# A change to a kernel

A Trainium2 kernel in Tile. Each change is traced through the code before it is run; then its result is given, and at the end why.

## The inputs

From the reference program:

~~~python
D_MODEL = 1024
BATCH = 1
SEQ = 512
DEPTH = 2
GRID_W = 64
CTX_LEN = 256
CONV_W = 512
CONV_K = 31
CONV_GROUPS = 8
RWKV_W = D_MODEL - CONV_W
HEAD = 64
N_HEADS = RWKV_W // HEAD
DECAY_RANK = 64
ICLR_RANK = 64
GATE_RANK = 160
SHIFT_K = 3
CONV_IN = 2 * CONV_W
RWKV_IN = 3 * RWKV_W + DECAY_RANK + ICLR_RANK + GATE_RANK
IN_COLS = CONV_IN + RWKV_IN
D_FF = -(-8 * D_MODEL // (3 * 256)) * 256
RMS_EPS = 1e-6
LN_EPS = 1e-5
GN_EPS = 64e-5
DECAY_SCALE = 0.606531
DEPTH_2 = 1
HEAD_DIM = 64
GQA_HEADS = 8
GQA_KV_HEADS = 2
GQA_GROUP = GQA_HEADS // GQA_KV_HEADS
DIFF_HEADS = 4
DIFF_V_DIM = 2 * HEAD_DIM
MIX_WIDTH = GQA_HEADS * HEAD_DIM + DIFF_HEADS * DIFF_V_DIM
A_Q_COLS = GQA_HEADS * HEAD_DIM
A_KV_COLS = GQA_KV_HEADS * HEAD_DIM
B_QK_COLS = DIFF_HEADS * 2 * HEAD_DIM
B_V_COLS = DIFF_HEADS * DIFF_V_DIM
QKV_COLS = A_Q_COLS + 2 * A_KV_COLS + 2 * B_QK_COLS + B_V_COLS
Q_BLOCK = 128
ROPE_THETA = 10000.0
N_EXPERTS = 32
TOP_K = 4
D_FF_2 = D_MODEL
SWIGLU_LIMIT = 7.0
def setup_inputs(seed=0):
    out = dict(first_inputs(seed))
    for name, value in second_inputs(seed + 1).items():
        if name != "x":
            out[name + "_2"] = value
    return out
def setup_inputs(seed=0):
    import zlib
    import numpy as np
    out = dict(_drawn_inputs(seed))
    spreads = {}
    factors = {'norm1_g': 3.325,
     'norm2_g': 4.054,
     'conv_b': 4.714,
     'cnorm_g': 6.199,
     'cnorm_b': 6.209,
     'decay_up': 3.767,
     'gn_g': 7.01,
     'gn_b': 6.611,
     'g_attn_2': 4.298,
     'gqa_q_norm_2': 8.0,
     'gqa_k_norm_2': 8.0,
     'diff_lambda_2': 2.799,
     'diff_subln_2': 3.944,
     'b_router_2': 17.981,
     'b_in_2': 8.0,
     'b_out_2': 25.687,
     'g_ffn_2': 2.785}
    for name, (base, spread) in spreads.items():
        noise = np.random.default_rng([zlib.crc32(name.encode()), seed]).standard_normal(out[name].shape)
        drawn = base * np.exp(spread * noise) if base else spread * noise
        out[name] = __import__('jax').numpy.asarray(drawn.astype(out[name].dtype))
    for name, factor in factors.items():
        out[name] = (out[name] * factor).astype(out[name].dtype)
    return out
~~~

## The kernel

This version passes the check below. Parts that the changes do not touch are left out, as marked.

~~~python
import math
from contextlib import ExitStack
import numpy as np
import concourse.bass as bass
from concourse import mybir
F32 = mybir.dt.float32
F32R = mybir.dt.float32r
I32 = mybir.dt.int32
U32 = mybir.dt.uint32
BF16 = mybir.dt.bfloat16
AF = mybir.ActivationFunctionType
ALU = mybir.AluOpType
# ... lines 13 to 15 left out
NX, NCX, NT = 512, 256, 768
# ... lines 17 to 98 left out
def consts2():
    C = {}
# ... lines 101 to 108 left out
    P = np.zeros((128, 128), f32)
    for c in range(128):
        if (c % 32) < 16:
            P[c + 16, c] = -1.0
        else:
            P[c - 16, c] = 1.0
    C["rot"] = P
    return flat(C)
def consts3():
    C = {}
# ... lines 119 to 137 left out
    C = {}
# ... lines 139 to 154 left out
AH = 2
# ... lines 156 to 159 left out
        self.K, self.n = K, n
        self.st = K.pss.tile([128, 512], F32, name="st")
        K.T.matmul(self.st[:, :n], K.zero, K.ones[:, :n], start=True, stop=False)
    def add(self, x, tl, c0=0, scale=1.0):
        K, n = self.K, tl[-1] + 128
# ... lines 165 to 170 left out
        K, n = self.K, self.n
# ... lines 172 to 178 left out
class Kern:
    def __init__(self, tc, A, pvat, out, dbg=None):
        self.tw, self.narrow = NT, False
        self.tc, self.nc, self.A, self.at, self.out = tc, tc.nc, A, pvat, out
        self.dbg_out = dbg or {}
        self.V, self.S, self.G, self.T = tc.nc.vector, tc.nc.scalar, tc.nc.gpsimd, tc.nc.tensor
# ... lines 185 to 199 left out
    def t3(self, name, dt=F32, cols=None):
        cols = cols or self.tw
        if cols > NT and not self.th:
# ... lines 203 to 207 left out
    def act(self, name, cols=NT):
# ... lines 209 to 214 left out
    def ps(self, name, th=None):
        if self.moe_ps:
            return self.ptp.tile([128, 512], F32, name=name, tag="tpx", bufs=2)
        th = self.th if th is None else th
        th = self.psh.get(th, th)
        return self.ppm.get(th, self.pp).tile([128, 512], F32, name=name, tag="d" + th, bufs=self.np[th])
    def rsqrt(self, t, n, name):
        V = self.V
        h = self.small("rs_h", n, I32)
        V.tensor_scalar(h, t.bitcast(I32), 1, None, op0=ALU.logical_shift_right)
# ... lines 225 to 237 left out
    def hilo(self, name, full, cols=NT, scale=1.0, lo=None):
        hi = self.act(name + "h", cols)[:, :cols]
        lo = (self.act(name + "l", cols) if lo is None else lo)[:, :cols]
        self.S.activation(hi, full, AF.Copy, scale=scale)
        if scale == 1.0:
            self.V.tensor_tensor(lo, full, hi.bitcast(F32), ALU.subtract)
        else:
            self.V.scalar_tensor_tensor(lo, full, scale, hi.bitcast(F32), op0=ALU.mult, op1=ALU.subtract)
        return hi, lo
    def raw(self):
        if self.spare:
            return self.spare.pop()
        return self.pw.tile([128, self.ada_w], F32, name="wraw", bufs=self.nw)
    def wload(self, src, cols=1024, pin=False):
# ... lines 252 to 255 left out
        hi = self.pw.tile([128, 1024], F32R, name="whi", bufs=self.nhl)[:, :cols]
        lo = self.pw.tile([128, 1024], F32R, name="wlo", bufs=self.nhl)[:, :cols]
        self.S.copy(hi, raw)
        i = self.V.tensor_tensor(lo, raw, hi.bitcast(F32), ALU.subtract)
        if pin:
            self.pin(i)
        return hi, lo
# ... lines 263 to 276 left out
    def flush(self, g, mid=None):
# ... lines 278 to 280 left out
        P = [[self.ps("dps")[:m, :n] for _, n in segs] for _, _, segs, _, m in q[:g]]
        for k in range(8):
            for _ in range(1 if k < 7 else 99):
                next(part, None)
            for (_, act, segs, _, m), (wh, wl), p in zip(q, W, P):
                h, l = act[k]
                w0, w1 = wh[:, k * m:(k + 1) * m], wl[:, k * m:(k + 1) * m]
                for ps, (o, n) in zip(p, segs):
# ... lines 289 to 291 left out
        for (_, _, segs, done, _), p in zip(q, P):
            for si, (seg, ps) in enumerate(zip(segs, p)):
# ... lines 294 to 305 left out
    def ada(self, w, cs, bname, mod, groups, pth=None):
        for g in groups:
            ps = self.ps("adaps", pth)
            for k in range(8):
                for hf in range(2048 // self.ada_w):
                    raw = self.raw()[:, :self.ada_w]
                    o = g * 2048 + hf * self.ada_w
                    self.nc.sync.dma_start(raw, w[k * 128:(k + 1) * 128, o:o + self.ada_w])
                    for j in range(self.ada_w // 512):
                        q = self.ada_w // 512 * hf + j
# ... lines 316 to 336 left out
        st = self.ps(name + "st")
# ... lines 338 to 362 left out
    def normmod(self, tiles, segs, a, b, name, streams=None, full=False, dst=None, bcs=None, ahead=False):
# ... lines 364 to 367 left out
        def low(k):
            h, l = out[k]
            self.pin(self.V.tensor_tensor(l, ts[k], h.bitcast(F32), ALU.subtract))
# ... lines 371 to 403 left out
    def normmod2(self, tiles, ms, g, a, b):
        V, S, T = self.V, self.S, self.T
# ... lines 406 to 410 left out
        m2 = self.small("n2b", 4)
        V.tensor_tensor(m2, r1, r1, ALU.mult)
        V.tensor_tensor(m2, m2, ms[:, 4:8], ALU.mult)
        V.tensor_scalar(m2, m2, 1e-6, None, op0=ALU.add)
        r2 = self.rsqrt(m2, 4, "n3")
# ... lines 416 to 437 left out
    def gn_center(self, t, segs, name, pin=False):
        for o, n in segs:
            ps = self.ps(name + "mu")[:, :n]
            self.T.matmul(ps, self.bmean, t[:, o:o + n], start=True, stop=True)
            i = self.V.tensor_tensor(t[:, o:o + n], t[:, o:o + n], ps, ALU.subtract)
# ... lines 443 to 447 left out
        st = self.ps(name + "st")
# ... lines 449 to 468 left out
        V = self.V
# ... lines 470 to 502 left out
    def scan_in(self, l, hp, kvs, kt=None, rt=None, kk=None):
        V, S, G, T, nc = self.V, self.S, self.G, self.T, self.nc
        c_out = l == 0
        nr = NT if c_out else NX
# ... lines 507 to 522 left out
        if kt is None:
            kt, rt, kk = (self.ph.tile([128, NT], F32, name="kr", tag="kr", bufs=3) for _ in range(3))
            nc.sync.dma_start(kk, kvs[6 * hp + 3])
            nc.sync.dma_start(rt[:, :nr], kvs[6 * hp + 2][:, :nr])
            nc.sync.dma_start(kt, kvs[6 * hp])
        S.copy(uh, raw)
        V.tensor_tensor(ul[0:64], raw[0:64, 0:256], uh[0:64, 0:256].bitcast(F32), ALU.subtract)
        V.tensor_tensor(ul[64:128], raw[64:128, 256:512], uh[64:128, 256:512].bitcast(F32), ALU.subtract)
        u3 = lambda t: t.rearrange("p (u t) -> p u t", t=64)
        kt3, rt3, kk3 = u3(kt), u3(rt), u3(kk)
        hk = self.hk[l]
        fs = ph.tile([128, 24], F32, name="fs", bufs=3)
        for d in range(2):
# ... lines 536 to 538 left out
            D = slice(128 * d, 128 * d + 128)
            D2 = slice(256 + 128 * d, 384 + 128 * d)
# ... lines 541 to 551 left out
            for b in range(3):
                B = slice(256 * b, 256 * b + 256)
# ... lines 554 to 558 left out
            V.tensor_tensor(a_, end, mid, ALU.subtract)
# ... lines 560 to 568 left out
            V.tensor_tensor(Fu, Fu, md[:, :, None].to_broadcast([128, 12, 64]), ALU.subtract)
            V.tensor_tensor(thw, F, thw, ALU.subtract)
            Er, sr, Ea, sa = (F, 1.0, thw, 1.0) if d == 0 else (thw, -1.0, F, -1.0)
            Er3, Ea3 = u3(Er), u3(Ea)
            for b in order[d]:
                U, ar = slice(4 * b, 4 * b + 4), AR[d, b]
# ... lines 575 to 584 left out
            V.tensor_tensor(t1, t1, kt, ALU.mult)
            V.tensor_tensor(tha, tha, kk, ALU.mult)
            for b in order[d]:
                U, bk = slice(4 * b, 4 * b + 4), BK[d, b]
                V.tensor_tensor(bk[:, :, 0:64], u3(tha)[:, U], u3(Eb)[:, U], ALU.mult)
                V.tensor_tensor(bk[:, :, 64:128], u3(t1)[:, U], u3(Eb)[:, U], ALU.mult)
            for q, b in enumerate(order[d]):
# ... lines 592 to 595 left out
                for i in range(4):
                    for s in range(2):
                        R = slice(64 * s, 64 * s + 64)
                        m, n = (bk, ar) if d == 0 else (ar, bk)
                        T.matmul(ps[R, o + i * 64:o + i * 64 + 64], m[R, i, 0:64], n[R, i, 0:64], start=True, stop=True)
                pz = ps[:, o:o + 256].rearrange("p (u c) -> p u c", c=64)
                for s in range(2):
                    L = slice(8 * b + 4 * s, 8 * b + 4 * s + 4)
# ... lines 604 to 608 left out
    def scan_inv(self, inv=None):
        V, S, G, T = self.V, self.S, self.G, self.T
# ... lines 611 to 615 left out
        V.transpose(out=yt, in_=zt)
# ... lines 617 to 620 left out
        for j in range(31):
# ... lines 622 to 625 left out
            V.tensor_tensor(O3[:, j + 1:32, 0:j + 1], O3[:, j + 1:32, 0:j + 1], prv, ALU.subtract)
        G1, G2 = (t.rearrange("p (l x) -> p l x", x=32) for t in (gt, yt))
        V.transpose(out=G1.rearrange("p l x -> p x l"), in_=O)
        V.transpose(out=G2.rearrange("p l x -> p x l"), in_=O3.rearrange("p i k -> p k i"))
        return G1, G2
    def scan_x(self, off, G1, G2):
        V, S, G, T = self.V, self.S, self.G, self.T
        X = self.X
        m1 = off
        for g in range(2):
            L = range(16 * g, 16 if g == 0 else 24)
            ps = self.ps("m1", "c")
            for e in L:
                C = slice((e % 16) * 32, (e % 16) * 32 + 32)
# ... lines 640 to 643 left out
            for P in (slice(32, 64), slice(96, 128)):
                S.copy(m1[P, L[0]:L[0] + len(L)].rearrange("p l x -> p (l x)"), ps[P, :32 * len(L)])
        ps = self.ps("xp", "c")
        for e in range(24):
            b, s, i = e // 8, e // 4 % 2, e % 4
            C = slice((4 * b + i) * 32, (4 * b + i) * 32 + 32)
# ... lines 650 to 654 left out
        for s in range(2):
            P = slice(64 * s, 64 * s + 32)
            S.activation(X[0][P, :, 32:64], px[P], AF.Copy, scale=-1.0)
            P = slice(64 * s + 32, 64 * s + 64)
            S.activation(X[1][P, :, 0:32], px[P], AF.Copy, scale=-1.0)
# ... lines 660 to 665 left out
    def scan_pre(self, l, hp, H):
        V, S, G, T, ph = self.V, self.S, self.G, self.T, self.ph
# ... lines 668 to 673 left out
        def early(q, d):
# ... lines 675 to 678 left out
            hv = (slice(0, 64), slice(64, 128))
# ... lines 680 to 684 left out
            for i in range(4):
                for h in range(2):
                    for s, R in enumerate(hv):
                        c = h ^ s
                        if c == 0 or w == 128:
                            o = 64 * (1 - c)
                            T.matmul(pss[s][64 * (1 - c):128 - 64 * c, i * 128 + 64 * c:i * 128 + w],
                                     bk[R, i, o:o + 64], ar[R, i, 64 * c:w], start=True, stop=True)
# ... lines 693 to 706 left out
            for i in range(4):
                for R in hv:
                    T.matmul(ps[R, i * 64:i * 64 + 64], ar[R, i, 0:64], ident[R, R], start=True, stop=True)
# ... lines 710 to 719 left out
        def late(q, d):
# ... lines 721 to 725 left out
            for i in range(4):
                for s in range(2):
                    R = slice(64 * s, 64 * s + 64)
                    T.matmul(ps[R, i * 128:i * 128 + 128], X[d][R, 4 * b + i], r[R, i], start=True, stop=True)
# ... lines 730 to 740 left out
            for i in range(4):
                j = i if d == 0 else 3 - i
                for s in range(2):
                    R = slice(64 * s, 64 * s + 64)
                    T.matmul(ps[R, j * 64:j * 64 + 64], kd[:, s, i, 0:64], uv[:, i, s, 64:128], start=True, stop=True)
                    if full:
                        T.matmul(ps[R, 256 + i * 64:256 + i * 64 + 64], uv[:, i, s, 64:128], kd[:, s, i, 64:128],
# ... lines 748 to 762 left out
        if hp < 3:
            y = ph.tile([128, NT], F32, name="y", bufs=2)
        else:
            y = self.ylast = self.pws.tile([128, NT], F32, name="ylast", tag="as")
        fc = ph.tile([128, 12, 2, 64], F32, name="fc", bufs=1)
        ls = [late(*t) for t in todo]
# ... lines 769 to 778 left out
        V, T, ph = self.V, self.T, self.ph
# ... lines 780 to 814 left out
    def scan_out(self, l, hp, y, kvs, segs, out=None):
        V, S, G, T = self.V, self.S, self.G, self.T
# ... lines 817 to 831 left out
        for (o, w), b in zip(segs, bc):
# ... lines 833 to 845 left out
    def token_terms(self, l, hp, kt, vt, rt, kvs, segs):
        V, S, G, T, nc = self.V, self.S, self.G, self.T, self.nc
        n = sum(w for _, w in segs)
        kk = self.kk_norm(l, hp, kt)
        nc.scalar.dma_start(kvs[6 * hp + 3], kk)
        vm = self.t3("vtok")
        for (o, w) in SEGS:
            ps = self.ps("vtp")
            for c in range(0, w, 128):
                T.transpose(ps[:, c:c + 128], vt[:, o + c:o + c + 128], self.cst("ident"))
# ... lines 856 to 860 left out
        G.tensor_tensor(rk[:, :n], rt[:, :n], kt[:, :n], ALU.mult)
# ... lines 862 to 866 left out
        for (o, w) in segs:
            ps = self.ps("bon")[:, :w]
            T.matmul(ps, bm, rk[:, o:o + w], start=True, stop=True)
            V.tensor_tensor(rk[:, o:o + w], ps, vt[:, o:o + w], ALU.mult)
# ... lines 871 to 877 left out
    def kk_norm(self, l, hp, kt):
        kr = self.ph2.tile([128, NT], F32, name="kk", bufs=1)
        self.V.tensor_scalar(kr, kt, self.pv(f"k_k{l}", hp), None, op0=ALU.mult)
# ... lines 881 to 883 left out
        for (o, n), b in zip(SEGS, bc):
# ... lines 885 to 887 left out
        V, S, G = self.V, self.S, self.G
# ... lines 889 to 909 left out
    def conv_taps(self, l, ci, z, segs, pool):
        V, S, G = self.V, self.S, self.G
# ... lines 912 to 916 left out
        for (o, n), zo in zip(segs, (0, 542)):
# ... lines 918 to 929 left out
    def conv_norm(self, l, ci, tiles, segs, mixd):
        V, S = self.V, self.S
        acc, sq, rb = tiles
        if sq is None:
            self.th = "c"
            sq, rb = (self.t3(t) if ci == 3 else self.ph2.tile([128, 832], F32, name=t, tag="tz", bufs=2)[:, :NT] for t in ("csq", "crb"))
# ... lines 936 to 940 left out
        for (o, w), b in zip(segs, bc):
# ... lines 942 to 950 left out
    def project(self, l, kvs, mixd, zd, lw):
        V, S, G, T, nc = self.V, self.S, self.G, self.T, self.nc
# ... lines 953 to 955 left out
        wa = self.wi_tile(l, 12, SEGS, "wa", self.ph2.tile([128, NT], F32, name="kvr", bufs=5))
# ... lines 957 to 961 left out
        V.tensor_tensor(self.ws[64:128], wa[0:64], self.ws[0:64].bitcast(F32), ALU.subtract)
        S.copy(self.as_[64:128], wa[64:128])
        V.tensor_tensor(self.as_[0:64], wa[64:128], self.as_[64:128].bitcast(F32), ALU.subtract)
# ... lines 965 to 968 left out
        for j in range(2):
            m = 128 if j == 0 else 32
            g = self.wi_tile(l, 13 + j, segs, f"sg{j}", self.ph2.tile([128, NT], F32, name=f"sg{j}", bufs=1))
# ... lines 972 to 974 left out
        for hp in range(4):
            kvr = []
            for j, (mt, w) in enumerate(((4 + hp, NT), (8 + hp, NT), (hp, n))):
                t = self.wi_tile(l, mt, SEGS if j < 2 else segs, "kvr", self.ph2.tile([128, NT], F32, name="kvr", bufs=5))
# ... lines 979 to 983 left out
            if hp == 0:
                open_e(self, lw)
                self.th = "e"
                H = self.scan_in(l, 0, kvs, kvr[0], kvr[2], kk)
# ... lines 988 to 1000 left out
    def conv_diag(self, l, ci, zd, segs, steps):
        V, S, G, T = self.V, self.S, self.G, self.T
# ... lines 1003 to 1010 left out
        nx = steps * 2 // 3 if len(segs) == 2 else steps
        groups = []
        for si, m in ((0, nx), (1, steps - nx)):
            cuts = [31 * g // m for g in range(m + 1)] if m else [0]
            groups += [(si, range(a, b)) for a, b in zip(cuts, cuts[1:])]
        if len(segs) == 2:
            groups = [groups[g // 3 * 2 + g % 3] if g % 3 < 2 else groups[nx + g // 3] for g in range(steps)]
# ... lines 1018 to 1031 left out
    def scans(self, l, kvs, mixd, zd, H, g, filler):
# ... lines 1033 to 1044 left out
        for hp in range(4):
# ... lines 1046 to 1052 left out
            R = next(pre)
            self.th = "c"
            y = self.scan_run(l, hp, R)
# ... lines 1056 to 1075 left out
    def mixer_out(self, l, kvs, mixd, mod, spill):
        V, nc = self.V, self.nc
        segs = SEGS if l == 0 else SEGS[:1]
        n = sum(w for _, w in segs)
        xt = [self.px.tile([128, NT if l == 0 else 512], F32, name="x", bufs=8) for _ in range(8)]
        act = []
        lo6 = self.act("mxl")
        def mix():
# ... lines 1084 to 1095 left out
        def last():
            out = []
            steps, more = self.scan_out(l, 3, self.ylast, kvs, segs, out), True
            while more:
                self.psh = {"": "g"}
                more = next(steps, "end") is None
# ... lines 1102 to 1104 left out
            y, lo = out[0], self.pws.tile([128, NT], F32R, name="as")
            self.S.copy(self.ws[:, :n], y[:, :n])
            V.tensor_tensor(lo[:, :n], y[:, :n], self.ws[:, :n].bitcast(F32), ALU.subtract)
            act.append((self.ws[:, :n], lo[:, :n]))
        tl = [o + t for o, w in segs for t in range(0, w, 128)]
        st = Stat(self, len(tl))
# ... lines 1111 to 1122 left out
        self.flush(g, mix)
# ... lines 1124 to 1127 left out
        V, S = self.V, self.S
# ... lines 1129 to 1180 left out
        V, G, T = self.V, self.G, self.T
        ps = self.ps(name + "rot")
# ... lines 1183 to 1187 left out
    def head_norm(self, t, segs, g):
# ... lines 1189 to 1192 left out
        for (o, w), b in zip(segs, bc):
# ... lines 1194 to 1202 left out
    def qkv(self, xt, ms, mod):
        V, S, G, T, nc = self.V, self.S, self.G, self.T, self.nc
# ... lines 1205 to 1210 left out
        self.k = [pq.tile([128, NT], F32, name=f"k{i}") for i in range(5)]
        self.vt = pq.tile([128, 6, 640], F32, name="vtok")
# ... lines 1213 to 1218 left out
        def val_post(vv, i, t0, ntile):
# ... lines 1220 to 1222 left out
            S.copy(self.vt[:, t0:t0 + ntile, i * 128:(i + 1) * 128],
# ... lines 1224 to 1255 left out
                self.rope(raw, dst, "q")
                if i < 8:
                    xb(i)
                    nc.sync.dma_start(self.xbs[i], xt[i][:, :512])
            return first, then
        def val(act, segs, i, t0, ntile):
            return (lambda: val_dense(act, segs, i)), (lambda vv: val_post(vv, i, t0, ntile))
        self.xbs = self.pd.tile([8, 128, 512], F32, name="xbs")
        piped([ctx_k(i) for i in range(5)])
        hx, xb = self.normmod2(xt, ms, self.pv("final_g"), a1, b1)
        piped([val(hc, cs, i, 4, 2) for i in range(5)])
        piped([lat(i) for i in range(13)] + [val(hx, xs, i, 0, 4) for i in range(5)])
    def lambda_col(self):
        V, S, T, nc = self.V, self.S, self.T, self.nc
        l = self.pc.tile([1, 256], F32, name="lamr")
        nc.sync.dma_start(l, self.A["lam"])
        pr = self.pc.tile([1, 64], F32, name="lamp")
        s = self.pc.tile([1, 4], F32, name="lams")
        for i in range(2):
            V.scalar_tensor_tensor(pr, l[:, 128 * i:128 * i + 64], 1.0, l[:, 128 * i + 64:128 * i + 128],
                                   op0=ALU.mult, op1=ALU.mult, accum_out=s[:, i:i + 1])
        S.activation(s[:, 0:2], s[:, 0:2], AF.Exp)
        V.tensor_tensor(s[:, 2:3], s[:, 1:2], s[:, 0:1], ALU.subtract)
        V.tensor_scalar(s[:, 2:3], s[:, 2:3], -0.2, None, op0=ALU.add)
        ps = self.ps("lam")
        T.matmul(ps[:, 0:1], self.ones[0:1, :], s[:, 2:3], start=True, stop=True)
        c = self.pc.tile([128, 1], F32, name="lamc")
# ... lines 1283 to 1289 stand in the diff
                self.S.activation(t[R, s], q[R], AF.Copy, scale=-0.125)
            else:
                self.G.tensor_scalar(t[R, s], q[R], -0.125, None, op0=ALU.mult)
# ... lines 1293 to 1300 stand in the diff
            C(first)(t[R, s], k[R])
            C(False)(t[N, s], k[R])
            for P in (R, N):
                self.V.tensor_tensor(lo[P, s], k[R], t[R, s].bitcast(F32), ALU.subtract)
        return t, lo
    def softmax(self, q, k, s, qt):
        V, S, T = self.V, self.S, self.T
        kh, kl = k
        Q = slice(qt * 128, (qt + 1) * 128)
        sc = self.psc.tile([128, NT], F32, name="sc")
        for N in (slice(0, 256), slice(256, 512), slice(512, 768)):
            T.matmul(sc[:, N], q[:, s, Q], kh[:, s, N], start=True, stop=False)
            T.matmul(sc[:, N], q[:, s, Q], kl[:, s, N], start=False, stop=True)
        nb = self.small("nb", 1)
        V.tensor_reduce(nb, sc, axis=AX.X, op=ALU.min)
        P = self.pP.tile([128, NT], F32, name="P")
        rs = self.small("rs", 1)
# ... lines 1318 to 1370 stand in the diff
                            st["P0"] = r
                            return
                        (P0, r0), (P1, r1) = st["P0"], r
# ... lines 1374 to 1392 stand in the diff
                    steps.append((first, then))
            def norm(m, sq):
                st = self.ptp.tile([128, 512], F32, name="tp")
                for t in range(4):
                    T.matmul(st[:, t:t + 1], sq[:, t * 128:(t + 1) * 128], self.ones[:, 0:1], start=True, stop=True)
                ms = self.small("ms", 4)
                V.tensor_scalar(ms, st[:, :4], 1.0 / 128, 1e-6, op0=ALU.mult, op1=ALU.add)
                r = self.rsqrt(ms, 4, "d")
                late.append([3, lambda: out(m, r)])
            def out(m, r):
                bc = self.ptp.tile([128, 512], F32, name="tp")
                for t in range(4):
                    T.matmul(bc[:, t * 128:(t + 1) * 128], r[:, t:t + 1].to_broadcast([128, 128]), self.cst("ident"),
# ... lines 1406 to 1416 stand in the diff
                x[0] -= 1
                if x[0] <= 0:
                    late.remove(x)
                    x[1]()
        for first, then in steps:
            wait.append((then, first()))
            if len(wait) > 2:
                f, r = wait.pop(0)
                f(r)
                tick()
        for f, r in wait:
            f(r)
        while late:
            tick()
        self.dbgl("mix2", [m[0].bitcast(F32) for m in mix])
        return mix
    def rows_ahead(self, mod):
        V, S, G, T, nc, A = self.V, self.S, self.G, self.T, self.nc, self.A
        self.yd = self.pd.tile([512, 1024], F32, name="yd")
        z = self.t3("zrow", F32, 512)
        G.memset(z, 0.0)
        for i in range(4):
            G.dma_start(self.yd[128 * i:128 * i + 128].rearrange("p (h n) -> p h n", h=2),
                        z[:, None, :].to_broadcast([128, 2, 512]))
        self.a22, self.b22 = a, b = self.modcols(mod, "g_ffn", 3, 4, "a22")
        ps = self.ps("rowp")
        for i, c in enumerate((a[:, :, 0], b[:, :, 0], mod[:, 40:48, 0])):
# ... lines 1444 to 1453 left out
        ps = self.ps("lcp")[:, 0:32]
# ... lines 1455 to 1462 left out
    def out_proj(self, mix, mod):
        V, S, G, T, nc, A = self.V, self.S, self.G, self.T, self.nc, self.A
# ... lines 1465 to 1476 left out
        for h in range(2):
            B = slice(1024 * h, 1024 * h + 1024)
            S.copy(self.bi[:, B], bi[h])
            V.tensor_tensor(self.bi[32:64, B], bi[h][32:64], self.bi[32:64, B].bitcast(F32), ALU.subtract)
# ... lines 1481 to 1484 left out
        st, lt = sc[:, 0:4], sc[0:32, 512:1024]
# ... lines 1486 to 1489 left out
        def then(m):
            C = slice(128 * m, 128 * m + 128)
# ... lines 1492 to 1501 left out
        for m in range(8):
# ... lines 1503 to 1506 left out
            self.dense(A["wo2"][m], mix, SEGS[:1], done)
# ... lines 1508 to 1518 left out
    def hilo2(self, m, scale):
        hi = self.pmx.tile([128, 512], F32R, name="mxh")
        lo = self.pmx.tile([128, 512], F32R, name="mxl")
        self.S.activation(hi, m, AF.Copy, scale=scale)
        if scale == 1.0:
            self.V.tensor_tensor(lo, m, hi.bitcast(F32), ALU.subtract)
        else:
            self.V.scalar_tensor_tensor(lo, m, scale, hi.bitcast(F32), op0=ALU.mult, op1=ALU.subtract)
        return hi, lo
# ... lines 1528 to 1530 left out
    def moe_route(self):
        V, S, G, T, nc = self.V, self.S, self.G, self.T, self.nc
# ... lines 1533 to 1563 left out
        ps = self.ps("pos")[:, 0:160].rearrange("p (t e) -> p t e", e=32)
# ... lines 1565 to 1574 left out
        def rows(trt, gm, n):
# ... lines 1576 to 1578 left out
            V.tensor_tensor(trt[:, :, :, 3], gm, trt[:, :, :, 2].bitcast(F32), ALU.subtract)
        g4 = pr.tile([128, 4, 4], F32, name="g4")
        V.tensor_tensor(g4, mx[:, :, 0:4], mx[:, :, 0:1].to_broadcast([128, 4, 4]), ALU.subtract)
# ... lines 1582 to 1584 left out
        V.tensor_reduce(sm, g4, axis=AX.X, op=ALU.add)
# ... lines 1586 to 1589 left out
        V.tensor_reduce(GM, over(q), axis=AX.X, op=ALU.add)
# ... lines 1591 to 1597 left out
        V.tensor_reduce(rank, gt, axis=AX.X, op=ALU.add)
        self.cap = pm.tile([128, 32], F32, name="cap")
        V.tensor_scalar(self.cap, rank, N_WIDE - 0.5, -64.0, op0=ALU.is_gt, op1=ALU.mult)
        V.tensor_scalar(self.cap, self.cap, 128.0, None, op0=ALU.add)
        ov = pr.tile([128, 32], F32, name="over")
        V.tensor_tensor(ov, ps[:, 4], self.cap, ALU.subtract)
        mxc = pr.tile([128, 1], F32, name="mxc")
        V.tensor_reduce(mxc, ov, axis=AX.X, op=ALU.max)
        V.tensor_scalar(mxc, mxc, 0.0, None, op0=ALU.max)
# ... lines 1607 to 1611 left out
        V.tensor_reduce(rc, rs, axis=AX.X, op=ALU.add)
        pmx = pr.tile([64, 2, 32], F32, name="permx")
        G.memset(pmx, 0.0)
        for i in range(2):
            P = slice(32 * i, 32 * i + 32)
            V.tensor_scalar(pmx[P, i], self.c3("iota32")[P], rc[P], None, op0=ALU.is_equal)
# ... lines 1618 to 1624 left out
        T.matmul(pi[0:1, 0:32], self.c3("pidx")[0:32], pmx[0:32, 0], start=True, stop=True)
        self.ids = pm.tile([1, 32], I32, name="ids")
        V.tensor_copy(self.ids, pi[0:1, 0:32])
        pt = self.ps("pgt")
        for t in range(4):
            T.transpose(pt[0:64, 128 * t:128 * t + 128], pg[:, t].rearrange("p a e -> p (a e)"), id_)
        pgt = pr.tile([64, 512], F32, name="pgt")
        S.copy(pgt, pt[0:64])
        po = self.ps("pgo")[:, 0:256].rearrange("p (t a e) -> p t a e", t=4, a=2)
        for t in range(4):
            T.matmul(po[:, t].rearrange("p a e -> p (a e)"), pgt[:, 128 * t:128 * t + 128], pmx.rearrange("p a e -> p (a e)"),
# ... lines 1636 to 1649 left out
        G.tensor_tensor(self.g3[:, :, 2], GM, gh.bitcast(F32), ALU.subtract)
# ... lines 1651 to 1658 left out
    def bias_rows(self):
        bo = self.pst.tile([128, 2, 1024], F32R, name="ex", bufs=2)[:, 0]
        self.S.copy(bo[0:96], self.bo[0:96])
        self.V.tensor_tensor(bo[32:64], self.bo[32:64], bo[32:64].bitcast(F32), ALU.subtract)
        self.bo = bo
    def out_bias(self, t):
        V, S, G, T = self.V, self.S, self.G, self.T
# ... lines 1666 to 1669 left out
        for hf in range(2):
            H = slice(hf * 512, (hf + 1) * 512)
# ... lines 1672 to 1691 left out
        V, T = self.V, self.T
        wide = wide or [True] * len(cols)
        r = []
        ps = self.ps("idx")
# ... lines 1696 to 1716 left out
    def split_t(self, x, scale, name):
        if name == "ex":
            t = self.pst.tile([128, 2, 1024], F32R, name="ex", bufs=2)
            hi, lo = t[:, 0], t[:, 1]
        else:
            hi, lo = (self.pst.tile([128, 1024], F32R, name=name + c) for c in "hl")
        def half(h):
# ... lines 1724 to 1727 left out
            H = slice(512 * h, 512 * h + 512)
            self.S.activation(hi[:, H], tp, AF.Copy, scale=scale)
            self.V.scalar_tensor_tensor(lo[:, H], tp, scale, hi[:, H].bitcast(F32), op0=ALU.mult, op1=ALU.subtract)
        return hi, lo, half
# ... lines 1732 to 1747 left out
    def wsplit(self, raw):
        hi = self.pe2.tile([128, 1024], F32R, name="ehi", bufs=4)
        lo = self.pe2.tile([128, 1024], F32R, name="elo", bufs=4)
        self.S.copy(hi, raw)
        self.wn += 1
        (self.G if self.wn % 6 == 0 else self.V).tensor_tensor(lo, raw, hi.bitcast(F32), ALU.subtract)
        return hi, lo
    def raw_e(self):
        return self.pew.tile([128, 2048], F32, name="eraw", bufs=6)
    def expert_in(self, wsrc, bias, xh, xl, side={}):
        V, S, T = self.V, self.S, self.T
# ... lines 1759 to 1761 left out
        for k in range(8):
            K = slice(k * 128, (k + 1) * 128)
            raw = self.wload_e(wsrc(k))
            for h in range(2):
                wh, wl = self.wsplit(raw[:, h * 1024:(h + 1) * 1024])
                for n in range(2):
                    N, W = slice(h * 1024 + n * 512, h * 1024 + (n + 1) * 512), slice(n * 512, (n + 1) * 512)
# ... lines 1769 to 1775 left out
        V, S = self.V, self.S
        xg = self.pst.tile([128, 1024], F32, name="xg")[:, :n]
        xl_ = self.pst.tile([128, 1024], F32, name="xlin")[:, :n]
        V.tensor_scalar(xg, glu, 7.0, None, op0=ALU.min)
        V.tensor_scalar(xl_, lin, 7.0, -7.0, op0=ALU.min, op1=ALU.max)
        th = self.pst.tile([128, 1024], F32, name="eth")[:, :n]
        S.activation(th, xg, AF.Tanh, scale=0.851)
        V.scalar_tensor_tensor(xl_, xl_, 1.0, xg, op0=ALU.add, op1=ALU.mult)
        V.scalar_tensor_tensor(xl_, th, 1.0, xl_, op0=ALU.add, op1=ALU.mult)
        return xl_
    def expert_out(self, wsrc, ah, al, store):
        T = self.T
        acc = self.pac2.tile([128, 1024], F32, name="acc2")
        for k in range(8):
# ... lines 1790 to 1792 left out
            K = slice(k * 128, (k + 1) * 128)
            for n in range(2):
                N = slice(n * 512, (n + 1) * 512)
# ... lines 1796 to 1799 left out
    def expert_in64(self, wsrc, sel, sz, x, side={}):
        T = self.T
        acc = self.pacc.tile([128, 2048], F32, name="acc")
        HV = (slice(0, 64), slice(64, 128))
# ... lines 1804 to 1808 left out
        for k in range(8):
            raw = self.wload_e(wsrc(k))
            for b in range(2):
                for h, R in enumerate(HV):
                    T.matmul(acc[R, 512 * b:512 * b + 512], x[:, k % 4, k // 4], raw[:, 1024 * b + 512 * h:1024 * b + 512 * h + 512],
# ... lines 1814 to 1818 left out
        T = self.T
# ... lines 1820 to 1831 left out
    def experts(self):
        V, S, G, T, A, nc = self.V, self.S, self.G, self.T, self.A, self.nc
# ... lines 1834 to 1850 left out
        def last(g, acc):
# ... lines 1852 to 1856 left out
            V.tensor_tensor(yl, y, yh.bitcast(F32), ALU.subtract)
            for t in range(4):
                for h in range(2):
                    ps, H, R = self.ps("yt"), slice(512 * h, 512 * h + 512), slice(64 * h, 64 * h + 64)
                    T.matmul(ps, P[R, t * 128:(t + 1) * 128], yh[R], start=True, stop=False)
                    T.matmul(ps, P[R, t * 128:(t + 1) * 128], yl[R], start=False, stop=True)
# ... lines 1863 to 1877 left out
        def pair(i):
# ... lines 1879 to 1881 left out
            for j, sl in zip(ii, self.slots(cols, o, self.trt, wide)):
# ... lines 1883 to 1886 left out
        for i in range(33):
# ... lines 1888 to 1916 left out
            else:
# ... lines 1918 to 1921 left out
                P = self.pst.tile([128, 1024], F32R, name="oht", tag="eth")[:, 0:512]
                S.copy(P, ps)
# ... lines 1924 to 1937 left out
        V, S, nc = self.V, self.S, self.nc
# ... lines 1939 to 1952 left out
    def overflow(self):
        tc, nc, V, S, G, T, A = self.tc, self.nc, self.V, self.S, self.G, self.T, self.A
        mc = nc.values_load(self.maxc[0:1, 0:1], min_val=0, max_val=512)
        with tc.If(mc > 0):
# ... lines 1957 to 1965 left out
            V.tensor_tensor(pos, pos, self.cap[:, None, :].to_broadcast([128, 4, 32]), ALU.subtract)
# ... lines 1967 to 1986 left out
            with tc.For_i(0, 32, 1) as e:
                for b in range(4):
# ... lines 1989 to 1993 left out
                    for h in range(2):
# ... lines 1995 to 1999 left out
                        V.tensor_tensor(bl, bi, bh.bitcast(F32), ALU.subtract)
# ... lines 2001 to 2029 left out
def open_w(K, ph, n3, na, np=8, nw=3, nhl=2, tw=NT, pw=None, **strands):
    E = lambda **k: ph.enter_context(K.tc.tile_pool(reuse_waits="tile", **k))
    if na:
        K.ada_w = 1024
        K.pw, K.pa = pw or E(name="pw", bufs=3), E(name="pa", bufs=1)
        K.na, K.nw, K.nhl, K.narrow = na, nw, nhl, tw < NT
    if n3:
        K.ph, K.pp = E(name="ph", bufs=1), E(name="pp", bufs=1, space=PSUM)
        K.tw = tw
        K.n3 = {"": n3, **{k: v[0] for k, v in strands.items()}}
        K.np = {"": np, **{k: v[1] for k, v in strands.items()}}
    K.phm, K.ppm, K.psh = {}, {}, {}
def open_e(K, ph):
    E = lambda **k: ph.enter_context(K.tc.tile_pool(reuse_waits="tile", **k))
    K.ph1 = E(name="phe", bufs=1, side="right")
    K.phm["e"] = K.ph1
    K.nk2 = dict(AR0=3, AR1=3, BK=6, BF=1, QB=3, R0=3)
def open_r(K, ph):
    E = lambda **k: ph.enter_context(K.tc.tile_pool(reuse_waits="tile", **k))
    pb = E(name="phi", bufs=1, side="right")
    K.inv = [pb.tile([128, 1024], F32, name=f"inv{i}") for i in range(3)]
    K.pw = E(name="pwr", bufs=2)
    K.ph = E(name="phr", bufs=1)
    K.pp = E(name="ppr", bufs=1, space=PSUM)
    K.ppc = E(name="ppc", bufs=1, space=PSUM)
    K.pyp = E(name="pyp", bufs=1, space=PSUM)
    K.phm, K.ppm, K.psh = dict(e=K.ph1), {}, dict(v="c", w="c")
    K.n3.update(c=3, v=1, f=1), K.np.update(e=1, b=3, c=1, f=1)
    K.ada_w, K.tw, K.nhl = 2048, NT, 2
    K.nw, K.nuv, K.nkd = 1, 3, 3
    for _ in range(3):
        K.ph.tile([128, NT], F32, name="kr", tag="kr", bufs=3)
# ... lines 2062 to 2064 left out
    K.ph.tile([128, NT], F32, name="cacc", tag="t3v", bufs=1)
    K.X = [K.ph.tile([128, 12, 64], F32, name=f"X{d}") for d in range(2)]
def mixer_consts(K, l):
    V = K.V
# ... lines 2069 to 2072 left out
    K.hb[l] = hb
# ... lines 2074 to 2076 left out
    K.hk[l] = hk
    cw = K.pl.tile([128, 124], F32, name=f"cw{l}")
    V.tensor_scalar(cw, K.pv(f"convw{l}"), 0.5, None, op0=ALU.mult)
    K.cw[l] = cw
def build(tc, A, pvat, out, dbg=None, stop=None):
    K = Kern(tc, A, pvat, out, dbg)
    nc = tc.nc
    V, S, G, T = K.V, K.S, K.G, K.T
    with ExitStack() as es:
        E = es.enter_context
        K.pc = E(tc.tile_pool(name="pc", bufs=1))
        K.psm = E(tc.tile_pool(name="psm", bufs=2))
        K.pd = E(tc.tile_pool(name="pd", bufs=2, space=DRAM))
        K.pls = E(ExitStack())
        K.pl = K.pls.enter_context(tc.tile_pool(name="pl", bufs=1))
        K.pvt = K.pc.tile([128, A["pv"].shape[1]], F32, name="pvt")
        nc.sync.dma_start(K.pvt, A["pv"])
        K.ct = K.pc.tile([128, CONST.shape[1]], F32, name="ct")
        nc.sync.dma_start(K.ct, A["const"])
        K.ones = K.pc.tile([128, 128], F32, name="ones")
        G.memset(K.ones, 1.0)
        K.id2 = K.pl.tile([128, 64], F32, name="id2")
        V.tensor_tensor(K.id2, K.cst("ident")[:, 0:64], K.cst("ident")[:, 64:128], ALU.add)
        K.half = K.pc.tile([128, 1], F32, name="half")
        G.memset(K.half, 0.5)
        K.zero = K.pc.tile([128, 128], F32, name="zero")
        G.memset(K.zero, 0.0)
        K.bmean = K.cst("bmean")
        K.hb, K.hk, K.cw = {}, {}, {}
# ... lines 2106 to 2108 left out
        if stop in ("att", "b2"):
            K.pxs = E(ExitStack())
            pw = K.pxs.enter_context(tc.tile_pool(name="pw", bufs=3))
# ... lines 2112 to 2115 left out
            xt = [K.px.tile([128, NT], F32, name="x", bufs=8) for _ in range(8)]
# ... lines 2117 to 2119 left out
            with ExitStack() as ph:
                open_w(K, ph, 8, 34, np=7, nhl=3, tw=512, pw=pw)
# ... lines 2122 to 2132 left out
        K.px = pin.enter_context(tc.tile_pool(name="px0", bufs=8, side="right", reuse_waits="tile"))
        xt = []
        for k in range(8):
            t = K.px.tile([128, NT], F32, name="x", bufs=8)
# ... lines 2137 to 2143 left out
        for l in range(2):
            mod = mods[l]
            mixer_consts(K, l)
            kvs = K.pd.tile([24, 128, NT], F32, name="kvs")
            mixd = K.pd.tile([8, 128, NT], F32, name="mixd")
# ... lines 2149 to 2151 left out
            with ExitStack() as lw:
                pws = K.pws = outer.enter_context(tc.tile_pool(name="pws", bufs=1, reuse_waits="tile"))
                K.ws = pws.tile([128, NT], F32R, name="ws")
                K.as_ = pws.tile([128, NT], F32R, name="as")
                with ExitStack() as ph:
                    open_w(K, ph, 0, 16)
                    with ExitStack() as p2:
                        p2.enter_context(tc.tile_pool(name="pad", bufs=1, space=PSUM, reuse_waits="tile")).tile([128, 512], F32, name="pad", bufs=4)
                        open_w(K, p2, 8, 0, np=4)
                        if l == 0:
                            K.spare = [K.raw()]
                            pw, K.pw, K.nw = K.pw, p2.enter_context(tc.tile_pool(name="pw0", bufs=1)), 15
                        bcs = K.normstat(xt, SEGS, "h") if l == 0 else K.spread(ms, SEGS, "h")
                        if l == 0:
                            K.ada(A["ada0"], cs, "ada_b0", mod, [0])
                            K.pw, K.nw = pw, 3
# ... lines 2168 to 2185 left out
            if stop == f"mix{l}":
# ... lines 2187 to 2190 left out
            else:
                K.pxs = outer
                K.pw = outer.enter_context(tc.tile_pool(name="pw", bufs=3, reuse_waits="tile"))
# ... lines 2194 to 2196 left out
            with ExitStack() as ph:
                EP = lambda st, **k: st.enter_context(tc.tile_pool(reuse_waits="tile", **k))
                K.nw, K.nhl, K.narrow, K.ada_w, K.na = 3, 3, l == 1, 1024, 14
                K.n3, K.np, K.tw = {"": 8}, {"": 6, "g": 1}, NT if l == 0 else 512
# ... lines 2201 to 2203 left out
                with ExitStack() as pm:
                    K.pa = EP(pm, name="pmo", bufs=1, side="right")
                    K.pmr = EP(pm, name="pmr", bufs=1, side="right")
                    if l == 0:
                        K.pw = EP(ph, name="pw", bufs=3)
# ... lines 2209 to 2215 left out
                if l == 0:
                    spill = K.pd.tile([8, 128, NT], F32, name="spill")
                    for k in range(8):
                        nc.scalar.dma_start(spill[k], xt[k])
            if l == 0:
                outer.close()
            if stop == f"l{l}":
                return
        second(K, es, mods[2], xt, ms, stop)
def second(K, es, mod, xt, ms, stop):
    tc, nc, A = K.tc, K.nc, K.A
    V, S, G, T = K.V, K.S, K.G, K.T
    right = es.enter_context(ExitStack())
    K.pq = right.enter_context(tc.tile_pool(name="pq", bufs=1, side="right", reuse_waits="tile"))
    with ExitStack() as ph:
        open_w(K, ph, 7, 16, np=4, nhl=3, tw=512, pw=K.pw, p=(5, 4))
        K.ct2 = K.pa.tile([128, CONST2.shape[1]], F32, name="ct2")
        nc.sync.dma_start(K.ct2, A["const2"])
        K.lam = K.lambda_col()
        K.rows_ahead(mod)
        K.qkv(xt, ms, mod)
        K.dbgl("q2", K.q)
        K.dbgl("k2", K.k)
        K.dbg("vt2", K.vt)
    K.pxs.close()
    K.pls.close()
    left = es.enter_context(ExitStack())
    K.px = left.enter_context(tc.tile_pool(name="px", bufs=1, reuse_waits="tile"))
# ... lines 2244 to 2260 stand in the diff
        E = lambda **k: right.enter_context(tc.tile_pool(bufs=1, side="right", reuse_waits="tile", **k))
        K.pm = E(name="pm")
        K.ct3 = K.pm.tile([128, CONST3.shape[1]], F32, name="ct3")
        nc.sync.dma_start(K.ct3, A["const3"])
        K.onesr = K.pm.tile([128, 128], F32R, name="onesr")
        S.copy(K.onesr, K.ones)
        K.onesb, K.trib = (K.pm.tile([128, 128], BF16, name=n) for n in ("onesb", "trib"))
        S.copy(K.onesb, K.ones)
        S.copy(K.trib, K.c3("tri"))
        K.pew = E(name="pew")
        prr = es.enter_context(ExitStack())
        K.prr = prr.enter_context(tc.tile_pool(name="prr", bufs=1, side="right", reuse_waits="tile"))
        xa = K.out_proj(mix, mod)
        K.dbgl("xa2", xa)
    if stop == "att":
        return
    left.close()
    with ExitStack() as p2:
        E = lambda **k: p2.enter_context(tc.tile_pool(reuse_waits="tile", **k))
        K.px1 = E(name="px1", bufs=1)
        K.ptp = E(name="ptp2", bufs=1, space=PSUM)
        K.moe_ps = True
        K.moe_route()
        prr.close()
        K.pst = E(name="pst", bufs=1)
        K.pe2 = E(name="pe2", bufs=1)
        K.pac2 = E(name="pac2", bufs=1, space=PSUM)
        K.pacc = E(name="pacc", bufs=1, space=PSUM)
# ... lines 2289 to 2314 left out
~~~

## The check

Each version is built for the chip and then run in the instruction-level simulator with its race detector on. The run must end, and the outputs must be finite and agree with the reference within bounds. A version can fail by a data race, a semaphore race, a deadlock, NaN or inf, wrong values, a read of memory that it has not written, or a refusal by the build. The simulator fills memory that was never written with NaN and refuses most reads of bytes that still belong to an earlier tile. Tile gives a tile its slot at its first write; tiles of one tag take their slots in the order in which the code first writes them, while other ready work may be reordered; a deadlock over slots is found when the kernel is built.

## Change 1, to the kernel above

~~~diff
--- before.py
+++ after.py
@@ -1283,7 +1283,7 @@
         V.tensor_copy(c, ps[:, 0:1])
         return c
     def split_q(self, q, first=False):
-        t = self.pqs.tile([128, 2, 512], F32R, name="QS", bufs=2)
+        t = self.pqs.tile([128, 2, 512], F32R, name="QS", bufs=3)
         for s in range(2):
             R, N = slice(64 * s, 64 * s + 64), slice(64 - 64 * s, 128 - 64 * s)
             if first or False:
@@ -1293,8 +1293,8 @@
             self.V.scalar_tensor_tensor(t[N, s], q[R], -0.125, t[R, s].bitcast(F32), op0=ALU.mult, op1=ALU.subtract)
         return t
     def split_k(self, k, first=False):
-        t = self.pqs.tile([128, 2, NT], F32R, name="KS", bufs=2)
-        lo = self.pqs.tile([128, 2, NT], F32R, name="KL", bufs=2)
+        t = self.pqs.tile([128, 2, NT], F32R, name="KS", bufs=3)
+        lo = self.pqs.tile([128, 2, NT], F32R, name="KL", bufs=3)
         for s in range(2):
             R, N = slice(64 * s, 64 * s + 64), slice(64 - 64 * s, 128 - 64 * s)
             C = lambda e: self.S.copy if e else self.G.tensor_copy
@@ -1318,53 +1318,59 @@
         S.activation(P, sc, AF.Exp, bias=nb, scale=-1.0, accum_out=rs)
         V.reciprocal(rs, rs)
         return P, rs
-    def ptrans(self, P, PT, qt):
+    def ptrans(self, P, PT, i2):
         for hf in range(2):
             tp = self.ptp.tile([128, 512], F32, name="tp")
             for i in range(3):
                 kt = 3 * hf + i
                 self.T.transpose(tp[:, i * 128:(i + 1) * 128], P[:, kt * 128:(kt + 1) * 128], self.cst("ident"))
-            self.S.copy(PT[:, 3 * hf:3 * hf + 3, qt * 128:(qt + 1) * 128],
+            self.S.copy(PT[:, 3 * hf:3 * hf + 3, i2 * 128:(i2 + 1) * 128],
                         tp[:, 0:384].rearrange("p (k z) -> p k z", z=128))
     def attention(self, mod):
         V, S, G, T, nc = self.V, self.S, self.G, self.T, self.nc
         lam = self.lam
         mix = [None] * 8
-        steps = []
+        def pt():
+            return self.pPT.tile([128, 6, 256], F32, name="PT")
         def gqa(j):
-            st = {}
-            for s in range(2):
-                for qt in range(4):
+            st, steps = {}, []
+            for qt in range(4):
+                for s in range(2):
                     def first(s=s, qt=qt):
-                        if qt == 0:
-                            if s == 0:
-                                if j == 0:
-                                    self.kg = self.split_k(self.k[0])
-                                st["q"] = self.split_q(self.q[j])
-                            st["PT", s] = self.pPT.tile([128, 6, 512], F32, name="PT")
+                        if s == 0 and qt == 0:
+                            if j == 0:
+                                self.kg = self.split_k(self.k[0])
+                            st["q"] = self.split_q(self.q[j])
+                        if qt % 2 == 0:
+                            st["PT", s, qt // 2] = pt()
                         return self.softmax(st["q"], self.kg, s, qt)
                     def then(r, s=s, qt=qt):
                         P, rs = r
                         V.tensor_scalar(P, P, rs, None, op0=ALU.mult)
-                        self.ptrans(P, st["PT", s], qt)
-                        if qt % AH == AH - 1:
-                            if s == 0 and qt == AH - 1:
-                                st["av"] = self.ps("av")
-                            R, C = slice(64 * s, 64 * s + 64), slice(128 * (qt + 1 - AH), 128 * qt + 128)
-                            for kt in range(6):
-                                T.matmul(st["av"][R, C], self.vt[:, kt, 64 * s:64 * s + 64], st["PT", s][:, kt, C],
-                                         start=kt == 0, stop=kt == 5)
-                            if s == 1 and qt == 3:
-                                mix[j] = self.hilo2(st["av"], 1.0)
+                        self.ptrans(P, st["PT", s, qt // 2], qt % 2)
+                        if qt % 2 == 0 or s == 0:
+                            return
+                        av, C = self.ps("av")[:, 0:256], slice(128 * (qt - 1), 128 * qt + 128)
+                        for kt in range(6):
+                            for z in range(2):
+                                T.matmul(av[64 * z:64 * z + 64], self.vt[:, kt, 64 * z:64 * z + 64],
+                                         st["PT", z, qt // 2][:, kt], start=kt == 0, stop=kt == 5)
+                        if qt == 1:
+                            mix[j] = [self.pmx.tile([128, 512], F32R, name=n) for n in ("mxh", "mxl")]
+                        hi, lo = mix[j]
+                        S.copy(hi[:, C], av)
+                        V.tensor_tensor(lo[:, C], av, hi[:, C].bitcast(F32), ALU.subtract)
                     steps.append((first, then))
+            return steps
         def diff(h):
-            st = {}
+            st, steps = {}, []
             for qt in range(4):
                 for z in range(2):
                     def first(z=z, qt=qt):
                         if qt == 0 and z == 0:
                             st["q"], st["k"] = self.split_q(self.q[4 + h], h == 0), self.split_k(self.k[1 + h], h == 0)
-                            st["PT"] = self.pPT.tile([128, 6, 512], F32, name="PT")
+                        if qt % 2 == 0 and z == 0:
+                            st["PT", qt // 2] = pt()
                         return self.softmax(st["q"], st["k"], z, qt)
                     def then(r, z=z, qt=qt):
                         if z == 0:
@@ -1374,19 +1380,18 @@
                         V.tensor_tensor(r1, r1, lam, ALU.mult)
                         V.tensor_scalar(P1, P1, r1, None, op0=ALU.mult)
                         V.scalar_tensor_tensor(P0, P0, r0, P1, op0=ALU.mult, op1=ALU.add)
-                        self.ptrans(P0, st["PT"], qt)
-                        if qt == AH - 1:
-                            st["av"] = self.ps("av")
-                        if qt % AH == AH - 1:
-                            C = slice(128 * (qt + 1 - AH), 128 * qt + 128)
+                        self.ptrans(P0, st["PT", qt // 2], qt % 2)
+                        if qt % 2:
+                            av, C = self.ps("av")[:, 0:256], slice(128 * (qt - 1), 128 * qt + 128)
                             for kt in range(6):
-                                T.matmul(st["av"][:, C], self.vt[:, kt, 128 + 128 * h:256 + 128 * h], st["PT"][:, kt, C],
+                                T.matmul(av, self.vt[:, kt, 128 + 128 * h:256 + 128 * h], st["PT", qt // 2][:, kt],
                                          start=kt == 0, stop=kt == 5)
+                            if qt == 1:
+                                st["m"] = self.pP.tile([128, 512], F32, name="m2", tag="m2", bufs=2)
+                            S.copy(st["m"][:, C], av)
                         if qt < 3:
                             return
-                        av = st["av"]
-                        m = self.pP.tile([128, 512], F32, name="m2", tag="m2", bufs=2)
-                        S.copy(m, av)
+                        m = st["m"]
                         sq = self.pP.tile([128, 512], F32, name="m2s", tag="m2", bufs=2)
                         S.activation(sq, m, AF.Square)
                         late.append([3, lambda: norm(m, sq)])
@@ -1406,11 +1411,11 @@
                              start=True, stop=True)
                 V.scalar_tensor_tensor(m, bc, self.pv("subln"), m, op0=ALU.mult, op1=ALU.mult)
                 mix[4 + h] = self.hilo2(m, 0.8)
-        late = []
+            return steps
+        late, steps = [], []
         for h in range(4):
-            diff(h)
-        for j in range(4):
-            gqa(j)
+            for two in zip(diff(h), gqa(h)):
+                steps += two
         wait = []
         def tick():
             for x in list(late):
@@ -2244,17 +2249,17 @@
     with ExitStack() as ph:
         E = lambda **k: ph.enter_context(tc.tile_pool(reuse_waits="tile", **k))
         K.pmx = E(name="pmx", bufs=8)
-        K.pw, K.nw, K.nhl = E(name="pw2", bufs=2), 2, 2
         K.ptp = E(name="ptp", bufs=3, space=PSUM)
         with ExitStack() as p2:
             E = lambda **k: p2.enter_context(tc.tile_pool(reuse_waits="tile", **k))
-            K.pP = E(name="pP", bufs=5)
-            K.pPT = E(name="pPT", bufs=2)
             K.pqs = E(name="pqs", bufs=2)
+            K.pP = E(name="pP", bufs=7)
+            K.pPT = E(name="pPT", bufs=5)
             K.psc = E(name="psc", bufs=2, space=PSUM)
             K.pp, K.np = E(name="pp2", bufs=1, space=PSUM), {"": 1}
             mix = K.attention(mod)
         E = lambda **k: ph.enter_context(tc.tile_pool(reuse_waits="tile", **k))
+        K.pw, K.nw, K.nhl = E(name="pw2", bufs=2), 2, 2
         K.psc = E(name="psc2", bufs=1, space=PSUM)
         K.pp, K.np = E(name="pp3", bufs=1, space=PSUM), {"": 3}
         right.close()
~~~

### Trace

1. The hunks, in order:
   - `QS`, `KS` and `KL` go from 2 to 3 buffers in `pqs`.
   - `ptrans` takes `i2`, and writes a PT tile now `[128, 6, 256]`.
   - `gqa` iterates qt outside s. It has a PT tile per (s, qt pair), one `av` per qt pair, and `mxh`/`mxl` filled in halves.
   - `diff` has a PT per qt pair, and `m` (tag `m2`) is filled in halves.
   - The step lists are returned and interleaved diff/gqa.
   - The pool `pw2` opens after `p2`. `pP` becomes 7 and `pPT` becomes 5.

2. Python scope. Does each list reach its loop? In `gqa`, `st, steps = {}, []` is local and `return steps` closes it. In `diff`, the return stands after the nested `out`, at the body level of `diff`. `zip(diff(h), gqa(h))` yields pairs of (first, then), and `steps += two` adds both. There are 8 steps each, so 16 per h and 64 in all. `late` is bound before any `then` runs. `j`, `s`, `z` and `qt` are function arguments or defaults, so no late binding is left.

3. Order for h = 0: step 0 is d(qt0,z0), 1 is g(qt0,s0), 2 is d(qt0,z1), 3 is g(qt0,s1), 4 is d(qt1,z0), and so on to 15. The driver calls `first(n+2)` before `then(n)`. `self.kg` is set at step 1, where s and qt are 0 and j is 0. Step 3 reads it later, and j = 1..3 read the same tile. `st["q"]` is also set before step 3.

4. PT tiles. Are both 128-column halves written before the matmul? For gqa pair 0, `then(1)` writes PT(0,0) columns 0:128 and `then(3)` writes PT(1,0) columns 0:128. `then(5)` writes PT(0,0) 128:256, and `then(7)` writes PT(1,0) 128:256 and runs the matmuls. For pair 1, steps 9, 11, 13 and 15 do the same at qt 2 and 3, with i2 0 and 1. `ptrans` fills kt 0..2 and 3..5, so all six planes exist. Each operand is `[:, kt]`, 256 columns, fully written.

5. PT slots. `pt()` is called for diff before gqa, but the first write of gqa PT(0,0) at step 1 precedes diff's at step 2. Does that upset five slots? First writes come as A0 (1), D0 (2), B0 (3), A1 (9), D1 (10), B1 (11). D0's last read is step 6, and A0's and B0's is step 7. Three live tiles fit in five, so call order is harmless.

6. P tiles and `rs`. Diff's P0 is now held from step n to `then(n+2)`, issued after `first(n+4)`. At most P(n)..P(n+4) are outstanding, 5 against 7 slots. The helper `small` is left out, so its count for `rs` is unknown. Could it cycle? The tensor_scalar that frees rs(n+1) needs nothing later. The release of rs(n) needs only P(n), P(n+2), rs(n) and rs(n+2). Even two slots allow rs(n), rs(n+1), free, rs(n+2). Ready work may pass the waiting Exp, so no cycle forms.

7. `QS`, `KS`, `KL`. For h = 0 the KS order is k[1] and then k[0], the latter held as `kg` to the end. k[2] takes the third slot. k[3] takes the slot of k[1], whose last reader is `first(14)`. The QS reads of one h end by steps 14 and 15, so three slots serve two live tiles plus the next. These waits point backwards only.

8. PSUM. `ptp` uses 3 banks. `psc` uses 2 tiles of 3072 bytes, which is 2 banks each, so 4. `pp2` uses 1. The total is 8, unchanged. Score slices 0:256 and 256:512 lie in one bank and 512:768 in the next.

9. The interleaved `av` chains for z = 0 and 1. Does the second `start` destroy the first's sum? z = 0 writes partitions 0..63, quadrants 0 and 1; z = 1 writes 64..127, quadrants 2 and 3. The Trainium skill's PSUM page states that the clear covers the bank times only the quadrants written, and that groups in different quadrants are independent. The chains differ in column tile while both use all 128 contraction rows, so the row-tile collision is not met. In diff a single 128-partition chain runs.

10. `av` evacuation. In gqa `S.copy(hi[:, C], av)` and then the Vector subtraction both read one bank. Tile orders accesses by two engines to the same bank of a tensor. The next `av` needs the only slot, freed by those reads. The subtraction has one PSUM input and one SBUF input, both `[128,256]`, and writes F32R in SBUF, all legal. The columns are C = 0:256 at qt 1 and 256:512 at qt 3, so `hi` and `lo` become complete. The list in `mix[j]` unpacks and indexes as the former pair did. Each of `mxh` and `mxl` has eight tiles for eight slots.

11. `m2` has two slots. For h = 0, m is first written at step 6 and completed at 14, then sq. The late entry counts 2, 1, 0 at steps 14, 15 and 16, and norm runs at 16. `out` is appended then, absent from the copied list, and runs at step 19. The next m is first written at step 22, after both old tiles have had their last use. At the end `while late: tick()` drains the last norm and out. There is no cycle, and m's two copied halves cover all of `Square`'s input.

12. `pw2`. Does attention use `K.pw`? Its printed calls include split_q, split_k, softmax, ptrans, hilo2, rsqrt and ps, none loading weights. The pool now opens once `p2` has left the stack, with `reuse_waits="tile"`, before `out_proj` loads. Its bytes overlie dead attention tiles, and its loads wait for them. The stack order stays nested.

13. SBUF per partition:
    - New `pqs`: 12288 + 18432 + 18432 = 49152, formerly 32768.
    - New `pP`: 21504 + 4096 = 25600, formerly 19456.
    - New `pPT`: 5·6144 = 30720, formerly 24576.
    - The sum is 105472 against 76800, up 28672.
    - Removed beneath it are wraw, whi and wlo at two each of 4096, 24576 bytes.
    - Net growth is 4096.

    With `pmx` 32768 and `pq` (eight 2048 q tiles, 15360 k, 15360 values = 47104) the named part is 185344. The Trainium skill's SBUF page gives about 208 KiB usable, 212992, leaving 27648 for `pc`, `psm` and `px`. The widths of `pvt` and `ct` and the tiles of `px` lie in omitted lines, so the total cannot be formed. Nothing printed exceeds the limit.

14. Weighing. No new slot wait forms a cycle, every half is written before it is read, and the arithmetic is the same per column. The riskiest new access is the paired z chains in one `av` bank, closed by disjoint quadrants from `av[64 * z:64 * z + 64]`. The remaining doubt is a build refusal for space, through 4096 added bytes over an unseen remainder. The forecast is a pass.

Verdict before the run: it passes the check (chance of passing: 77 in 100).

### Result

The version passed the check. It also gave the right result on a Trainium2 chip.

## Why change 1 passed

A near version read memory that it had not written, or went out of bounds:

~~~text
RuntimeError: Attempt to read data for sbuf tensor PT_24015 (id: 2453) accessed memory that's potentially conflicting with
  - hxl_22677 (line 211, 
~~~

From that version to this one:

~~~diff
--- before.py
+++ after.py
@@ -1343,10 +1343,10 @@
                             st["q"] = self.split_q(self.q[j])
                         if qt % 2 == 0:
-                            st["PT", s] = pt()
+                            st["PT", s, qt // 2] = pt()
                         return self.softmax(st["q"], self.kg, s, qt)
                     def then(r, s=s, qt=qt):
                         P, rs = r
                         V.tensor_scalar(P, P, rs, None, op0=ALU.mult)
-                        self.ptrans(P, st["PT", s], qt % 2)
+                        self.ptrans(P, st["PT", s, qt // 2], qt % 2)
                         if qt % 2 == 0 or s == 0:
                             return
@@ -1355,5 +1355,5 @@
                             for z in range(2):
                                 T.matmul(av[64 * z:64 * z + 64], self.vt[:, kt, 64 * z:64 * z + 64],
-                                         st["PT", z][:, kt], start=kt == 0, stop=kt == 5)
+                                         st["PT", z, qt // 2][:, kt], start=kt == 0, stop=kt == 5)
                         if qt == 1:
                             mix[j] = [self.pmx.tile([128, 512], F32R, name=n) for n in ("mxh", "mxl")]
@@ -1371,5 +1371,5 @@
                             st["q"], st["k"] = self.split_q(self.q[4 + h], h == 0), self.split_k(self.k[1 + h], h == 0)
                         if qt % 2 == 0 and z == 0:
-                            st["PT"] = pt()
+                            st["PT", qt // 2] = pt()
                         return self.softmax(st["q"], st["k"], z, qt)
                     def then(r, z=z, qt=qt):
@@ -1381,9 +1381,9 @@
                         V.tensor_scalar(P1, P1, r1, None, op0=ALU.mult)
                         V.scalar_tensor_tensor(P0, P0, r0, P1, op0=ALU.mult, op1=ALU.add)
-                        self.ptrans(P0, st["PT"], qt % 2)
+                        self.ptrans(P0, st["PT", qt // 2], qt % 2)
                         if qt % 2:
                             av, C = self.ps("av")[:, 0:256], slice(128 * (qt - 1), 128 * qt + 128)
                             for kt in range(6):
-                                T.matmul(av, self.vt[:, kt, 128 + 128 * h:256 + 128 * h], st["PT"][:, kt],
+                                T.matmul(av, self.vt[:, kt, 128 + 128 * h:256 + 128 * h], st["PT", qt // 2][:, kt],
                                          start=kt == 0, stop=kt == 5)
                             if qt == 1:
~~~

The place that could most easily break is the name under which a PT tile is kept. The driver runs `wait.append((then, first()))` and pops once more than two are waiting, so `first(n+2)` executes before `then(n)`.

In diff, step 8 (qt 2, z 0) allocates a new PT before `then(6)` (qt 1, z 1) has filled and multiplied the old one. `st["PT", qt // 2] = pt()` stores it under key 1, and `then(6)` still finds key 0. In gqa, `first(9)` precedes `then(7)`; `st["PT", s, qt // 2]` separates those two in the same way.

The near version used `st["PT"]` and `st["PT", s]`. There `then(6)` would write columns 128:256 of the new tile and read all 256, columns 0:128 unwritten. `then(7)` would read an s 0 tile with nothing written.

Its message is a read of a PT tile whose bytes conflict with `hxl`, an earlier tile. The diff matmul at `then(6)` is the likely first reader, since the message names no instruction pair. The deciding rule, from the stated check, is the refusal of bytes that still belong to an earlier tile; the order comes from the code.

Other risks close: the two z chains use disjoint quadrants (PSUM page), and three live PT tiles fit five slots.

The trace in hindsight. The forecast was right. Step 4 decided it, by pairing each write with its matmul, and step 3 stated the order `first(n+2)` before `then(n)`. The trace never joined the two: it did not ask whether `first(8)` or `first(9)` rebinds the entry that `then(6)` or `then(7)` looks up. Step 14 named the z chains as the riskiest access, not that lookup. Step 6 rested on the left-out `small`, step 13 on left-out widths, the q tiles' among them. Recounted, the three attention pools hold 105472 bytes against 76800; with `pmx` and the trace's figure for `pq`, about 27,500 remain of about 208 KiB. The pass settles the doubts about space and about `rs` slots.

To carry over. When one tile is split into several per loop and allocation runs steps ahead of use, check that each dictionary key still names the old tile when the delayed closure reads it.
